# A change to a kernel

A Trainium2 kernel in Tile for eight cores. Each change is traced through the code before it is run; then its result is given, and at the end why.

## The inputs

From the reference program:

~~~python
D_MODEL = 1024
BATCH = 1
SEQ = 1024
DEPTH = 2
MIX_WIDTH = D_MODEL
ATT_WIDTH = MIX_WIDTH // 2
FOURIER_WIDTH = MIX_WIDTH - ATT_WIDTH
N_HEADS = 8
HEAD_DIM = ATT_WIDTH // (2 * N_HEADS)
V_HEAD_DIM = 2 * HEAD_DIM
N_FGROUPS = 4
FGROUP_DIM = FOURIER_WIDTH // N_FGROUPS
IN_COLS = 3 * ATT_WIDTH + FOURIER_WIDTH
D_FF = ((8 * D_MODEL + 3 * 256 - 1) // (3 * 256)) * 256
Q_BLOCK = 128
LN_EPS = 1e-5
SUBLN_EPS = 1e-5
ALPHA = (2.0 * DEPTH) ** 0.25
BETA = (8.0 * DEPTH) ** -0.25
LAMBDA_STD = 0.1
kernel_name = 'hymba_diffattn_fnet_deepnorm_encoder'
_drawn_inputs = setup_float32
def setup_float32(seed: int = 0) -> dict:
    key = jax.random.key(0)
    ks = jax.random.split(key, 16)
    f32 = jnp.float32
    nrm = lambda k, shape: jax.random.normal(k, shape, f32)
    return {
        'x': nrm(ks[0], (BATCH, SEQ, D_MODEL)),
        'ln_in_g': 1.0 + 0.01 * nrm(ks[1], (D_MODEL,)),
        'ln_in_b': 0.01 * nrm(ks[2], (D_MODEL,)),
        'w_in': nrm(ks[3], (DEPTH, D_MODEL, IN_COLS)) * D_MODEL ** -0.5,
        'lam_params': LAMBDA_STD * nrm(ks[4], (DEPTH, 4, HEAD_DIM)),
        'subln_g': 1.0 + 0.01 * nrm(ks[5], (DEPTH, V_HEAD_DIM)),
        'w_f': nrm(ks[6], (DEPTH, N_FGROUPS, FGROUP_DIM, FGROUP_DIM)) * FGROUP_DIM ** -0.5,
        'b_f': 0.01 * nrm(ks[7], (DEPTH, FOURIER_WIDTH)),
        'w_o': nrm(ks[8], (DEPTH, MIX_WIDTH, D_MODEL)) * (MIX_WIDTH ** -0.5 * BETA),
        'ln1_g': 1.0 + 0.01 * nrm(ks[9], (DEPTH, D_MODEL)),
        'ln1_b': 0.01 * nrm(ks[10], (DEPTH, D_MODEL)),
        'w_gu': nrm(ks[11], (DEPTH, D_MODEL, 2 * D_FF)) * D_MODEL ** -0.5,
        'w_down': nrm(ks[12], (DEPTH, D_FF, D_MODEL)) * (D_FF ** -0.5 * BETA),
        'ln2_g': 1.0 + 0.01 * nrm(ks[13], (DEPTH, D_MODEL)),
        'ln2_b': 0.01 * nrm(ks[14], (DEPTH, D_MODEL)),
    }
def setup_float32(seed=0):
    import zlib
    import numpy as np
    out = dict(_drawn_inputs(seed))
    spreads = {}
    factors = {'ln_in_g': 4.741,
     'ln_in_b': 2.824,
     'lam_params': 4.736,
     'subln_g': 35.763,
     'b_f': 33.919,
     'ln1_g': 3.685,
     'ln1_b': 3.479,
     'ln2_g': 3.815,
     'ln2_b': 3.603}
    for name, (base, spread) in spreads.items():
        noise = np.random.default_rng([zlib.crc32(name.encode()), seed]).standard_normal(out[name].shape)
        drawn = base * np.exp(spread * noise) if base else spread * noise
        out[name] = __import__('jax').numpy.asarray(drawn.astype(out[name].dtype))
    for name, factor in factors.items():
        out[name] = (out[name] * factor).astype(out[name].dtype)
    return out
def setup_inputs():
    return {k: jnp.asarray(v).astype(jnp.bfloat16) for k, v in setup_float32(0).items()}
~~~

## The kernel

This version passes the check below.

~~~python
import math
import numpy as np
import concourse.bass as bass
from concourse import mybir
BF = mybir.dt.bfloat16
H = mybir.dt.float16
F = mybir.dt.float32
FR = mybir.dt.float32r
AF = mybir.ActivationFunctionType
OP = mybir.AluOpType
AX = mybir.AxisListType
GROUPS = [list(range(8))]
ALPHA = (2.0 * 2) ** 0.25
EPS = 1e-5
NB = 11
def input_shard_spec():
    eight = ("core_a", "core_b", "hbm")
    return {
        "x": (None, eight, None),
        "w_f": (None, ("core_a", "core_b"), None, "hbm"),
        "b_f": (None, eight),
    }
def _tables():
    n = np.arange(1024)
    tt = np.arange(512).reshape(256, 2).T.reshape(512)
    ang = 2 * np.pi * ((np.outer(n[:512], tt)) % 1024) / 1024
    cs = np.stack([np.cos(ang) / 32, np.sin(ang) / 32])
    cs = cs.reshape(2, 4, 128, 512).transpose(2, 0, 1, 3).reshape(128, 2 * 4 * 512)
    m = np.arange(128)
    ang = 2 * np.pi * ((np.outer(m, m)) % 128) / 128
    cc = np.stack([np.cos(ang), np.sin(ang)]).transpose(1, 0, 2).reshape(128, 256) / math.sqrt(128)
    alt = np.where(n % 2 == 0, 1.0, -1.0).reshape(8, 128).T / 32
    ident = np.eye(128)
    small = np.concatenate([cc, ident, alt], 1).astype(np.float16)
    slopes = 2.0 ** -np.arange(1, 9)
    aug = np.zeros((8, 3, 2, 1024), np.float32)
    for c in range(8):
        s = slopes[c]
        aug[c, 0, 0] = s * n
        aug[c, 0, 1] = 1
        aug[c, 1, 0] = -1
        aug[c, 1, 1] = s * n
        aug[c, 2, 0] = 1
        aug[c, 2, 1] = -s * n
    d = -2.0 * np.maximum(m[None, :] - m[:, None], 0)
    diag = np.stack([s * d for s in slopes]).astype(np.float16)
    return cs.astype(np.float16), small, aug, diag, ident.astype(np.float32)
def kernel(tc, ins, outs):
    nc = tc.nc
    V, S, G, T = nc.vector, nc.scalar, nc.gpsimd, nc.tensor
    cs_np, small_np, aug_np, diag_np, ident_np = _tables()
    cs_d = nc.inline_tensor(cs_np, name="cs_tab")
    small_d = nc.inline_tensor(small_np, name="small_tab")
    aug_d = nc.inline_tensor(aug_np, name="aug_tab")
    diag_d = nc.inline_tensor(diag_np, name="diag_tab")
    ident_d = nc.inline_tensor(ident_np, name="ident_tab")
    pid = nc.sync.partition_id()
    from contextlib import ExitStack
    with ExitStack() as es:
        cp = es.enter_context(tc.sbuf_pool(name="const", bufs=1))
        wp = es.enter_context(tc.sbuf_pool(name="wring", bufs=NB))
        ap = es.enter_context(tc.sbuf_pool(name="acts", bufs=1))
        tp = es.enter_context(tc.sbuf_pool(name="tmp", bufs=3))
        pp = es.enter_context(tc.psum_pool(name="ps", bufs=1))
        def bank(tag, bufs, dt=F, cols=512):
            return pp.tile([128, cols], dt, tag=tag, bufs=bufs, name="ps" + tag)
        bS = lambda: bank("S", 3, F, 1024)
        bC = lambda: bank("C", 2)
        bCh = lambda: bank("C", 2, H, 1024)
        xt = cp.tile([128, 1024], BF, name="xt")
        nc.sync.dma_start(out=xt[:], in_=ins["x"][0])
        ident32 = cp.tile([128, 128], F, name="ident32")
        nc.scalar.dma_start(out=ident32[:], in_=ident_d[:, :])
        prow = cp.tile([88, 128], BF, name="prow")
        lnv = [ins["ln_in_g"], ins["ln_in_b"]]
        for k in range(2):
            nc.scalar.dma_start(out=prow[8 * k:8 * k + 8, :], in_=lnv[k].rearrange("(a p) -> a p", p=128))
        nm = ["ln1_g", "ln1_b", "ln2_g", "ln2_b"]
        for k, n in enumerate(nm):
            nc.scalar.dma_start(out=prow[16 + 16 * k:32 + 16 * k, :], in_=ins[n].rearrange("l (a p) -> (l a) p", p=128))
        nc.scalar.dma_start(out=prow[80:82, 0:64], in_=ins["subln_g"][:, :])
        nc.scalar.dma_start(out=prow[80:82, 64:128], in_=ins["b_f"][:, :])
        nc.scalar.dma_start(out=prow[82:84, 0:64], in_=ins["b_f"][:, :])
        small = cp.tile([128, 392], H, name="small")
        pieces = {}
        gate = [None]
        def dma(out, in_):
            d = nc.sync.dma_start(out=out, in_=in_)
            if gate[0] is not None:
                tc.add_manual_dep(d.ins, gate[0].ins.name, mybir.DependencyInfo(mybir.DependencyClass.Sync, mybir.DependencyReason.DATA), reason="gate")
            return d
        def wtile(key):
            t = wp.tile([128, 4096], BF, tag="w", name="w")
            pieces[key] = t
            return t
        def load_in(l):
            w = ins["w_in"][l].rearrange("(k p) n -> p k n", p=128)
            for half, c0 in (("vu", 1024), ("qk", 0)):
                for q in range(2):
                    t = wtile((l, half, q))
                    dma(out=t[:].rearrange("p (k n) -> p k n", k=4), in_=w[:, 4 * q:4 * q + 4, c0:c0 + 1024])
        def load_o(l):
            wa = ins["w_o"][l, 0:512].rearrange("(r p) n -> p r n", p=64)
            wf = ins["w_o"][l, 512:1024].rearrange("(r p) n -> p r n", p=64)
            for q in range(2):
                t = wtile((l, "o", q))
                tv = t[:].rearrange("p (k n) -> p k n", k=4)
                dma(out=tv[0:64], in_=wa[:, 4 * q:4 * q + 4, :])
                dma(out=tv[64:128], in_=wf[:, 4 * q:4 * q + 4, :])
        def load_ffn(l, lo_=0, hi_=17):
            wg = ins["w_gu"][l].rearrange("(k p) n -> p k n", p=128)
            wd = ins["w_down"][l].rearrange("(k p) n -> p k n", p=128)
            def gu(j):
                t = wtile((l, "gu", j))
                tv = t[:].rearrange("p (k n) -> p k n", k=8)
                dma(out=tv[:, :, 0:256], in_=wg[:, :, 256 * j:256 * j + 256])
                dma(out=tv[:, :, 256:512], in_=wg[:, :, 2816 + 256 * j:2816 + 256 * j + 256])
            def dn(i):
                t = wtile((l, "dn", i))
                n = min(4, 22 - 4 * i)
                dma(out=t[:, 0:n * 1024].rearrange("p (k n) -> p k n", k=n), in_=wd[:, 4 * i:4 * i + n, :])
            seq = []
            for i in range(6):
                seq += [(gu, j) for j in (2 * i, 2 * i + 1) if j < 11] + [(dn, i)]
            for f, i in seq[lo_:hi_]:
                f(i)
        load_in(0)
        nc.sync.dma_start(out=small[:], in_=small_d[:, :])
        lamt = cp.tile([128, 256], BF, name="lamt")
        nc.sync.dma_start(out=lamt[:], in_=ins["lam_params"].rearrange("l a d -> (l a d)").unsqueeze(0).to_broadcast([128, 256]))
        wf_sb = cp.tile([128, 2, 64], BF, name="wf_sb")
        nc.sync.dma_start(out=wf_sb[:], in_=ins["w_f"].rearrange("l o c d -> c (l o) d"))
        Q = cp.tile([128, 1024], FR, name="Q")
        KL = cp.tile([128, 1024], FR, name="KL")
        KR = cp.tile([128, 1024], FR, name="KR")
        for i, t in enumerate((Q, KL, KR)):
            for b in (32, 96):
                nc.sync.dma_start(out=t[b:b + 2, :].bitcast(F), in_=aug_d[bass.ds(pid, 1), i].rearrange("o r n -> (o r) n"))
        D = cp.tile([128, 128], H, name="D")
        nc.sync.dma_start(out=D[:], in_=diag_d[bass.ds(pid, 1)].rearrange("o r n -> (o r) n"))
        CS = cp.tile([128, 2, 4, 512], H, name="CS")
        nc.sync.dma_start(out=CS[:].rearrange("p a k n -> p (a k n)"), in_=cs_d[:, :])
        bc = {}
        bcsrc = {"in_g": ins["ln_in_g"][:], "in_b": ins["ln_in_b"][:]}
        for l in range(2):
            for n in nm:
                bcsrc[f"{n}{l}"] = ins[n][l]
        def load_bc(*keys):
            for key in keys:
                t = ap.tile([128, 1024], BF, tag="bc", bufs=4, name="bc")
                nc.sync.dma_start(out=t[:], in_=bcsrc[key].unsqueeze(0).to_broadcast([128, 1024]))
                bc[key] = t
        load_bc("in_g", "in_b")
        ident16 = small[:, 256:384]
        cch = small[:, 0:256].rearrange("p (a c) -> p a c", a=2)
        alt = small[:, 384:392]
        nhalf = cp.tile([128, 8], F, name="nhalf")
        G.memset(nhalf[:], -0.5)
        v_sb = cp.tile([128, 8, 64], H, name="v_sb")
        u_sb = cp.tile([128, 8, 128], H, name="u_sb")
        mixR = cp.tile([128, 8, 128], H, name="mixR")
        qsc = cp.tile([128, 1], F, name="qsc")
        V.memset(qsc[0:64, :], 32.0 ** -0.5)
        V.memset(qsc[64:128, :], 1.0)
        prow32 = cp.tile([88, 128], F, name="prow32")
        V.memset(prow32[:], 0.0)
        V.tensor_copy(prow32[0:82, :], prow[0:82, :])
        V.tensor_copy(prow32[64:84, 0:64], prow[64:84, 0:64])
        pps = bC()
        T.transpose(pps[:, 0:88], prow32[:], ident32[0:88, 0:88])
        pT = cp.tile([128, 88], F, name="pT")
        V.tensor_copy(pT[:], pps[:, 0:88])
        def pcol(key):
            if key == "in":
                return 0, 8
            n, l = key
            b = 16 if n == "ln1" else 48
            return b + 8 * l, b + 16 + 8 * l
        def ln_stats(z):
            st = tp.tile([128, 2, 6], F, name="st")
            for i in range(2):
                V.bn_stats(out=st[:, i, :], in_=z[:, 512 * i:512 * i + 512])
            mv = tp.tile([128, 2], F, name="mv")
            V.bn_aggr(out=mv[:], in_=st[:])
            ve = tp.tile([128, 1], F, name="ve")
            V.tensor_scalar(out=ve[:], in0=mv[:, 1:2], scalar1=EPS, scalar2=None, op0=OP.add)
            rs = tp.tile([128, 1], F, name="rs")
            G.tensor_tensor(out=rs[:], in0=ve[:], in1=nhalf[:, 0:1], op=OP.pow)
            return mv, rs
        def norm_to(out, z, mv, rs, eng=None, sl=slice(None)):
            (eng or V).tensor_scalar(out=out[:, sl], in0=z[:, sl], scalar1=mv[:, 0:1], scalar2=rs[:], op0=OP.subtract, op1=OP.mult)
        def residual(t32, gk, bk):
            hres = ap.tile([128, 1024], F, tag="hres", bufs=2, name="hres")
            G.tensor_tensor(out=hres[:], in0=t32[:], in1=bc[gk][:], op=OP.mult)
            G.tensor_tensor(out=hres[:], in0=hres[:], in1=bc[bk][:], op=OP.add)
            return hres
        def to_inproj(z, key):
            mv, rs = ln_stats(z)
            t32 = ap.tile([128, 1024], F, name="t32")
            norm_to(t32, z, mv, rs)
            gc, bcl = pcol(key)
            hi = ap.tile([128, 8, 128], H, name="hi")
            lo = ap.tile([128, 8, 128], H, name="lo")
            v32 = ap.tile([128, 8, 128], F, name="v32")
            pst = bS()
            for half in range(2):
                ps = pst[:, 512 * half:512 * half + 512]
                for k in range(4):
                    kt = 4 * half + k
                    T.transpose(ps[:, 128 * k:128 * k + 128], t32[:, 128 * kt:128 * kt + 128], ident32[:])
                for k in range(4):
                    kt = 4 * half + k
                    src = ps[:, 128 * k:128 * k + 128]
                    S.activation(hi[:, kt, :], src, AF.Identity, scale=pT[:, gc + kt:gc + kt + 1], bias=pT[:, bcl + kt:bcl + kt + 1])
                    V.tensor_scalar(out=v32[:, kt, :], in0=src, scalar1=pT[:, gc + kt:gc + kt + 1], scalar2=pT[:, bcl + kt:bcl + kt + 1], op0=OP.mult, op1=OP.add)
                V.tensor_tensor(out=lo[:, 4 * half:4 * half + 4, :], in0=v32[:, 4 * half:4 * half + 4, :], in1=hi[:, 4 * half:4 * half + 4, :], op=OP.subtract)
            return hi, lo, t32
        def inproj(l, hi, lo):
            pvu = bS()
            pv, pu = pvu[:, 0:512], pvu[:, 512:1024]
            for kt in range(8):
                w = pieces[(l, "vu", kt // 4)][:].rearrange("p (k n) -> p k n", k=4)
                for i, p in enumerate((pv, pu)):
                    T.matmul(p, lhsT=hi[:, kt, :], rhs=w[:, kt % 4, 512 * i:512 * i + 512], start=kt == 0, stop=kt == 7)
            vs = ap.tile([128, 8, 64], H, name="vs")
            us = ap.tile([128, 8, 128], H, name="us")
            S.activation(vs[:], pv.rearrange("p (s d) -> p s d", s=8), AF.Copy)
            usv = us[:].rearrange("p (g h) c -> p g h c", h=2)
            puv = pu.rearrange("p (g c) -> p g c", g=4)
            V.tensor_copy(usv[:, :, 0, :], puv)
            S.activation(usv[:, :, 1, :], puv, AF.Copy)
            qk = ap.tile([128, 8, 128], FR, name="qk")
            pqk = bS()
            banks = [pqk[:, 0:512], pqk[:, 512:1024]]
            for x, src in enumerate((hi, lo)):
                for s in range(8):
                    p = banks[s // 4]
                    o = 128 * (s % 4)
                    for kt in range(8):
                        w = pieces[(l, "qk", kt // 4)][:].rearrange("p (k n) -> p k n", k=4)
                        for side in range(2):
                            T.matmul(
                                p[64 * side:64 * side + 64, o:o + 128],
                                lhsT=w[:, kt % 4, 512 * side + 64 * s:512 * side + 64 * s + 64],
                                rhs=src[:, kt, :],
                                start=(x == 0 and s % 4 == 0 and kt == 0),
                                stop=(x == 1 and s % 4 == 3 and kt == 7),
                                skip_group_check=True,
                            )
            S.activation(qk[:, 0:4, :].rearrange("p s r -> p (s r)"), banks[0], AF.Copy, scale=qsc[:])
            V.tensor_scalar(out=qk[:, 4:8, :].rearrange("p s r -> p (s r)"), in0=banks[1], scalar1=qsc[:], scalar2=None, op0=OP.mult)
            return vs, us, qk
        def a2a_in(vs, us, qk):
            pat = "R p S f -> S p R f"
            v3 = lambda t, b: t[b:b + 32, :].rearrange("p (r f) -> p r f", r=8)
            with tc.collective(replica_groups=GROUPS, shared_outs=[v_sb[:], u_sb[:], Q[:], KL[:], KR[:]], sems=2) as cc:
                n = cc.remote_dma_broadcast_einops(u_sb[:], us[:], remote_sem=cc.sems[0], rearrange=pat)
                n += cc.remote_dma_broadcast_einops(v_sb[:], vs[:], remote_sem=cc.sems[0], rearrange=pat)
                cc.wait_inc(cc.sems[0], n, acquire=[v_sb[:], u_sb[:]])
                n = 0
                for c in range(2):
                    n += cc.remote_dma_broadcast_einops(v3(Q, 64 * c), qk[32 * c:32 * c + 32], remote_sem=cc.sems[1], rearrange=pat)
                    for kk in (KL, KR):
                        n += cc.remote_dma_broadcast_einops(v3(kk, 64 * c), qk[64 + 32 * c:96 + 32 * c], remote_sem=cc.sems[1], rearrange=pat)
                cc.wait_inc(cc.sems[1], n, acquire=[Q[:], KL[:], KR[:]])
                return cc.last_trigger
        def fourier_weights(l):
            ab = ap.tile([128, 2, 128], H, tag="ab", bufs=2, name="ab")
            ps = bC()
            for i in range(2):
                T.matmul(ps[:, 64 * i:64 * i + 64], lhsT=cch[:, i, :], rhs=wf_sb[:, l, :], start=True, stop=True)
            for i in range(2):
                V.tensor_copy(ab[:, 0, 64 * i:64 * i + 64], ps[:, 0:64])
                V.tensor_scalar(out=ab[:, 1, 64 * i:64 * i + 64], in0=ps[:, 64:128], scalar1=2.0 * i - 1, scalar2=None, op0=OP.mult)
            return ab
        def attention(l, ab, mixT):
            st = {}
            def fourier_g():
                uf = ap.tile([128, 2, 4, 128], H, name="uf")
                V.tensor_tensor(out=uf[:, 0], in0=u_sb[:, 0:4, :], in1=u_sb[:, 4:8, :], op=OP.add)
                V.tensor_tensor(out=uf[:, 1], in0=u_sb[:, 0:4, :], in1=u_sb[:, 4:8, :], op=OP.subtract)
                g = ap.tile([128, 2, 512], H, name="g")
                g5 = tp.tile([128, 1], H, name="g5")
                pg = bS()
                for a in range(2):
                    for e in range(2):
                        for kt in range(4):
                            o = 512 * a + 256 * e
                            T.matmul(pg[:, o:o + 256], lhsT=uf[:, e, kt, :], rhs=CS[:, a, kt, 256 * e:256 * e + 256], start=e == 0 and kt == 0, stop=e == 1 and kt == 3, skip_group_check=True)
                    if a == 0:
                        S.activation(g[:, a, :], pg[:, 0:512], AF.Copy)
                    else:
                        V.tensor_copy(g[:, a, :], pg[:, 512:1024])
                p5 = bC()
                for kt in range(4):
                    T.matmul(p5[:, 0:1], lhsT=uf[:, 0, kt, :], rhs=alt[:, kt:kt + 1], start=kt == 0, stop=kt == 3)
                V.tensor_copy(g5[:], p5[:, 0:1])
                st["g"] = g, g5
            def fourier_y():
                g, g5 = st["g"]
                py, p6 = bC(), bC()
                for a in range(2):
                    T.matmul(py[:], lhsT=ab[:, a, :], rhs=g[:, a, :], start=a == 0, stop=a == 1)
                T.matmul(p6[:, 0:1], lhsT=ab[:, 0, :], rhs=g5[:], start=True, stop=True)
                b0, b1 = pT[0:64, 82 + l:83 + l], pT[64:128, 80 + l:81 + l]
                m = mixT[64:128].rearrange("p s r -> p (s r)")
                S.activation(m[:, 0:512].rearrange("p (j e) -> p e j", e=2), py[0:64, :].rearrange("p (e j) -> p e j", e=2), AF.Identity, bias=b0)
                S.activation(m[:, 1022:512:-2], py[64:128, 1:256], AF.Identity, bias=b1)
                S.activation(m[:, 1023:512:-2], py[64:128, 256:512], AF.Identity, bias=b1)
                S.activation(m[:, 512:513], p6[64:128, 0:1], AF.Identity, bias=b1)
            def scores(t):
                bs = [bS(), bS()]
                q = slice(128 * t, 128 * t + 128)
                for c in range(2):
                    T.matmul(bs[c][:, q], lhsT=ident16, rhs=D[:], start=True, stop=False, skip_group_check=True)
                for h in range(2):
                    lo_, hi_, mid = 512 * h, 512 * h + 512, 128 * t + 128
                    seg = []
                    if mid > lo_:
                        seg.append((KL, lo_, min(hi_, mid)))
                    if mid < hi_:
                        seg.append((KR, max(lo_, mid), hi_))
                    for i, (kk, a, b) in enumerate(seg):
                        for c in range(2):
                            T.matmul(
                                bs[c][:, a:b],
                                lhsT=Q[64 * c:64 * c + 34, q],
                                rhs=kk[64 * c:64 * c + 34, a:b],
                                start=i == 0 and t // 4 != h,
                                stop=i == len(seg) - 1,
                                skip_group_check=True,
                            )
                st["s", t] = bs
            def soft(t, c):
                if c == 0:
                    st["p", t] = ap.tile([128, 2, 1024], H, tag="P", bufs=3, name="P")
                    st["nm", t] = tp.tile([128, 2], F, name="nm")
                    st["l", t] = tp.tile([128, 2], F, name="l")
                bs, nm, ls = st["s", t], st["nm", t], st["l", t]
                V.tensor_reduce(out=nm[:, c:c + 1], in_=bs[c][:], axis=AX.X, op=OP.max, negate=True)
                S.activation(st["p", t][:, c, :], bs[c][:], AF.Exp, bias=nm[:, c:c + 1], accum_out=ls[:, c:c + 1])
            def coef(t):
                ls = st["l", t]
                r1 = tp.tile([128, 1], F, name="r1")
                V.reciprocal(r1[:], ls[:, 1:2])
                nq = tp.tile([128, 1], F, name="nq")
                V.scalar_tensor_tensor(out=nq[:], in0=ls[:, 0:1], scalar=neglam[:, l:l + 1], in1=r1[:], op0=OP.mult, op1=OP.mult)
                dg = tp.tile([128, 128], H, name="dg")
                V.tensor_scalar(out=dg[:], in0=ident16, scalar1=nq[:], scalar2=None, op0=OP.mult)
                e = tp.tile([128, 1], F, name="e")
                V.tensor_scalar(out=e[:], in0=ls[:, 0:1], scalar1=ls[:, 0:1], scalar2=EPS, op0=OP.mult, op1=OP.mult)
                st["dg", t], st["e", t] = dg, e
            def at(t, half):
                if half == 0:
                    st["a", t] = ap.tile([128, 8, 128], H, tag="AT", bufs=2, name="AT")
                P = st["p", t]
                ps = bC()
                for k in range(4):
                    kt = 4 * half + k
                    for c, rhs in enumerate((ident16, st["dg", t][:])):
                        T.matmul(ps[:, 128 * k:128 * k + 128], lhsT=P[:, c, 128 * kt:128 * kt + 128], rhs=rhs, start=k == 0 and c == 0, stop=k == 3 and c == 1, skip_group_check=True)
                S.activation(st["a", t][:, 4 * half:4 * half + 4, :].rearrange("p k q -> p (k q)"), ps[:], AF.Copy)
            def pv(t):
                ps = bC()
                for kt in range(8):
                    T.matmul(ps[:, 0:64], lhsT=st["a", t][:, kt, :], rhs=v_sb[:, kt, :], start=kt == 0, stop=kt == 7)
                ss = tp.tile([128, 1], F, name="ss")
                junk = tp.tile([128, 64], F, name="junk")
                S.activation(junk[:], ps[:, 0:64], AF.Square, accum_out=ss[:])
                ve = tp.tile([128, 1], F, name="ve2")
                V.scalar_tensor_tensor(out=ve[:], in0=ss[:], scalar=1.0 / 64, in1=st["e", t][:], op0=OP.mult, op1=OP.add)
                rs = tp.tile([128, 1], F, name="rs2")
                G.tensor_tensor(out=rs[:], in0=ve[:], in1=nhalf[:, 0:1], op=OP.pow)
                if t % 2 == 0:
                    st["on", t // 2] = tp.tile([128, 2, 64], H, name="on")
                st["pv", t] = ps, rs
            def fin(t):
                ps, rs = st["pv", t]
                V.tensor_scalar(out=st["on", t // 2][:, t % 2, :], in0=ps[:, 0:64], scalar1=rs[:], scalar2=None, op0=OP.mult)
            def oT(j):
                ps = bCh()
                for t in range(2):
                    T.transpose(ps[0:64, 128 * t:128 * t + 128], st["on", j][:, t, :], ident16)
                S.activation(mixT[0:64, 2 * j:2 * j + 2, :].rearrange("p s r -> p (s r)"), ps[0:64, 0:256], AF.Copy, scale=gsub[:, l:l + 1])
            E = mybir.EngineType
            with tc.manual_schedule(engines={E.PE, E.Activation, E.DVE}):
                fourier_g()
                for n in range(11):
                    if 0 <= n - 2 < 8:
                        pv(n - 2)
                    if n < 8:
                        scores(n)
                        soft(n, 0)
                    if n == 0:
                        fourier_y()
                    if 0 <= n - 2 < 8:
                        fin(n - 2)
                    if 0 <= n - 1 < 8:
                        at(n - 1, 0)
                    if n < 8:
                        soft(n, 1)
                        coef(n)
                    if 0 <= n - 1 < 8:
                        at(n - 1, 1)
                    if n >= 4 and n % 2 == 0:
                        oT((n - 4) // 2)
        def oproj(l, hres, mixT):
            pat = "R p S f -> S p R f"
            with tc.collective(replica_groups=GROUPS, shared_outs=[mixR[:]], sems=1) as cc:
                n = cc.remote_dma_broadcast_einops(mixR[64:128], mixT[64:128], remote_sem=cc.sems[0], rearrange=pat)
                n += cc.remote_dma_broadcast_einops(mixR[0:64], mixT[0:64], remote_sem=cc.sems[0], rearrange=pat)
                cc.wait_inc(cc.sems[0], n, acquire=[mixR[:]])
            zs = ap.tile([128, 1024], F, tag="zs", bufs=1, name="zs")
            zp = bS()
            for half in range(2):
                z = zp[:, 512 * half:512 * half + 512]
                for r in range(8):
                    w = pieces[(l, "o", r // 4)][:].rearrange("p (k n) -> p k n", k=4)
                    T.matmul(z, lhsT=mixR[:, r, :], rhs=w[:, r % 4, 512 * half:512 * half + 512], start=r == 0, stop=r == 7)
                sl = slice(512 * half, 512 * half + 512)
                V.scalar_tensor_tensor(out=zs[:, sl], in0=hres[:, sl], scalar=ALPHA, in1=z, op0=OP.mult, op1=OP.add)
            return zs
        def ffn(l, zs):
            mv, rs = ln_stats(zs)
            t16 = ap.tile([128, 1024], H, name="t16")
            norm_to(t16, zs, mv, rs)
            t32 = ap.tile([128, 1024], F, name="t32")
            norm_to(t32, zs, mv, rs, eng=G)
            gc, bcl = pcol(("ln1", l))
            ps = bCh()
            for kt in range(8):
                T.transpose(ps[:, 128 * kt:128 * kt + 128], t16[:, 128 * kt:128 * kt + 128], ident16)
            h1T = ap.tile([128, 8, 128], H, name="h1T")
            for kt in range(8):
                g_, b_ = pT[:, gc + kt:gc + kt + 1], pT[:, bcl + kt:bcl + kt + 1]
                src = ps[:, 128 * kt:128 * kt + 128]
                if kt % 2 == 0:
                    S.activation(h1T[:, kt, :], src, AF.Identity, scale=g_, bias=b_)
                else:
                    V.tensor_scalar(out=h1T[:, kt, :], in0=src, scalar1=g_, scalar2=b_, op0=OP.mult, op1=OP.add)
            hres = residual(t32, f"ln1_g{l}", f"ln1_b{l}")
            accp = bS()
            acc = [accp[:, 0:512], accp[:, 512:1024]]
            gb = [bS(), bS()]
            def gu(j):
                p = gb[j // 2 % 2][:, 512 * (j % 2):512 * (j % 2) + 512]
                w = pieces[(l, "gu", j)][:].rearrange("p (k n) -> p k n", k=8)
                for kt in range(8):
                    T.matmul(p, lhsT=h1T[:, kt, :], rhs=w[:, kt, :], start=kt == 0, stop=kt == 7)
                th = tp.tile([128, 256], F, name="th")
                S.activation(th[:], p[:, 0:256], AF.Tanh, scale=0.5)
                x1 = tp.tile([128, 256], F, name="x1")
                V.scalar_tensor_tensor(out=x1[:], in0=th[:], scalar=1.0, in1=p[:, 0:256], op0=OP.add, op1=OP.mult)
                act = tp.tile([128, 256], H, name="act")
                V.scalar_tensor_tensor(out=act[:], in0=x1[:], scalar=0.5, in1=p[:, 256:512], op0=OP.mult, op1=OP.mult)
                return act
            def down(j, act):
                ps = bCh()
                for i in range(2):
                    T.transpose(ps[:, 128 * i:128 * i + 128], act[:, 128 * i:128 * i + 128], ident16)
                aT = tp.tile([128, 256], H, name="aT")
                S.activation(aT[:], ps[:, 0:256], AF.Copy)
                for i in range(2):
                    kt = 2 * j + i
                    w = pieces[(l, "dn", kt // 4)][:].rearrange("p (k n) -> p k n", k=4)
                    for half in range(2):
                        T.matmul(acc[half], lhsT=aT[:, 128 * i:128 * i + 128], rhs=w[:, kt % 4, 512 * half:512 * half + 512], start=kt == 0, stop=kt == 21)
            prev = None
            for j in range(11):
                a = gu(j)
                if prev is not None:
                    down(j - 1, prev)
                prev = a
            down(10, prev)
            zs2 = ap.tile([128, 1024], F, tag="zs", bufs=1, name="zs")
            for half in range(2):
                sl = slice(512 * half, 512 * half + 512)
                V.scalar_tensor_tensor(out=zs2[:, sl], in0=hres[:, sl], scalar=ALPHA, in1=acc[half], op0=OP.mult, op1=OP.add)
            return zs2
        hi, lo, t32 = to_inproj(xt, "in")
        lsum = cp.tile([128, 4], F, name="lsum")
        lprod = cp.tile([128, 4, 32], F, name="lprod")
        lv = lamt[:].rearrange("p (m k d) -> p m k d", m=4, k=2)
        V.tensor_tensor(out=lprod[:], in0=lv[:, :, 0, :], in1=lv[:, :, 1, :], op=OP.mult)
        V.tensor_reduce(out=lsum[:], in_=lprod[:], axis=AX.X, op=OP.add)
        lexp = cp.tile([128, 2, 2], F, name="lexp")
        S.activation(lexp[:].rearrange("p a b -> p (a b)"), lsum[:], AF.Exp)
        neglam = cp.tile([128, 2], F, name="neglam")
        V.tensor_tensor(out=neglam[:], in0=lexp[:, :, 1], in1=lexp[:, :, 0], op=OP.subtract)
        gsub = cp.tile([64, 2], F, name="gsub")
        for l in range(2):
            li = 0.8 - 0.6 * math.exp(-0.3 * l)
            V.tensor_scalar(out=neglam[:, l:l + 1], in0=neglam[:, l:l + 1], scalar1=-li, scalar2=None, op0=OP.add)
            V.tensor_scalar(out=gsub[:, l:l + 1], in0=pT[0:64, 80 + l:81 + l], scalar1=1.0 - li, scalar2=None, op0=OP.mult)
        abs_ = [fourier_weights(l) for l in range(2)]
        for l in range(2):
            vs, us, qk = inproj(l, hi, lo)
            gate[0] = a2a_in(vs, us, qk)
            if l == 0:
                load_o(0)
                load_ffn(0)
            else:
                load_ffn(1, 4, 17)
            gate[0] = None
            hres = residual(t32, *(("ln2_g0", "ln2_b0") if l else ("in_g", "in_b")))
            load_bc(f"ln1_g{l}", f"ln1_b{l}")
            mixT = ap.tile([128, 8, 128], H, name="mixT")
            attention(l, abs_[l], mixT)
            zs = oproj(l, hres, mixT)
            if l == 0:
                load_in(1)
                load_o(1)
                load_ffn(1, 0, 4)
            load_bc(f"ln2_g{l}", f"ln2_b{l}")
            zs2 = ffn(l, zs)
            if l == 0:
                hi, lo, t32 = to_inproj(zs2, ("ln2", 0))
        mv, rs = ln_stats(zs2)
        t32 = ap.tile([128, 1024], F, name="t32")
        norm_to(t32, zs2, mv, rs)
        yo = ap.tile([128, 1024], BF, name="yo")
        ov = outs[0][0].rearrange("(r p) f -> p r f", p=128)
        evs = [wp.tile([128, 4096], BF, tag="w", name="w") for _ in range(2)]
        evs = [t[:].rearrange("p (r f) -> p r f", r=8) for t in evs]
        with tc.collective(replica_groups=GROUPS, shared_outs=evs, sems=2) as cc:
            for h in range(2):
                sl = slice(512 * h, 512 * h + 512)
                V.tensor_tensor(out=t32[:, sl], in0=t32[:, sl], in1=bc["ln2_g1"][:, sl], op=OP.mult)
                V.tensor_tensor(out=yo[:, sl], in0=t32[:, sl], in1=bc["ln2_b1"][:, sl], op=OP.add)
                n = cc.remote_dma_broadcast_einops(evs[h], yo[:, sl], remote_sem=cc.sems[h], repeat="R p f -> S p R f")
                cc.wait_inc(cc.sems[h], n, acquire=[evs[h]])
                nc.sync.dma_start(out=ov[:, :, sl], in_=evs[h])
~~~

## The check

Each version is built for the chip and then run in the instruction-level simulator with its race detector on. The run must end, and the outputs must be finite and agree with the reference within bounds. A version can fail by a data race, a semaphore race, a deadlock, NaN or inf, wrong values, a read of memory that it has not written, or a refusal by the build. The simulator fills memory that was never written with NaN and refuses most reads of bytes that still belong to an earlier tile. Tile gives a tile its slot at its first write; tiles of one tag take their slots in the order in which the code first writes them, while other ready work may be reordered; a deadlock over slots is found when the kernel is built.

## Change 1, to the kernel above

~~~diff
--- before.py
+++ after.py
@@ -55,18 +55,34 @@
     diag_d = nc.inline_tensor(diag_np, name="diag_tab")
     ident_d = nc.inline_tensor(ident_np, name="ident_tab")
     pid = nc.sync.partition_id()
-    from contextlib import ExitStack
+    from contextlib import ExitStack, contextmanager
     with ExitStack() as es:
         cp = es.enter_context(tc.sbuf_pool(name="const", bufs=1))
         wp = es.enter_context(tc.sbuf_pool(name="wring", bufs=NB))
         ap = es.enter_context(tc.sbuf_pool(name="acts", bufs=1))
         tp = es.enter_context(tc.sbuf_pool(name="tmp", bufs=3))
-        pp = es.enter_context(tc.psum_pool(name="ps", bufs=1))
-        def bank(tag, bufs, dt=F, cols=512):
-            return pp.tile([128, cols], dt, tag=tag, bufs=bufs, name="ps" + tag)
-        bS = lambda: bank("S", 3, F, 1024)
-        bC = lambda: bank("C", 2)
-        bCh = lambda: bank("C", 2, H, 1024)
+        pp = es.enter_context(tc.psum_pool(name="psc", bufs=1))
+        cur = [None]
+        def bank(pool, tag, bufs, dt=F, cols=512):
+            return pool.tile([128, cols], dt, tag=tag, bufs=bufs, name="ps" + tag)
+        def bA():
+            return bank(cur[0], "A", 3)
+        def bB():
+            return bank(cur[0], "B", 3)
+        def bS():
+            return bank(cur[0], "S", 3, F, 1024)
+        def bC():
+            return bank(pp, "C", 2)
+        def bCh():
+            return bank(pp, "C", 2, H, 1024)
+        def phase(name):
+            @contextmanager
+            def f():
+                with tc.psum_pool(name=name, bufs=1) as p:
+                    cur[0] = p
+                    yield
+                cur[0] = None
+            return f()
         xt = cp.tile([128, 1024], BF, name="xt")
         nc.sync.dma_start(out=xt[:], in_=ins["x"][0])
         ident32 = cp.tile([128, 128], F, name="ident32")
@@ -202,9 +218,8 @@
             hi = ap.tile([128, 8, 128], H, name="hi")
             lo = ap.tile([128, 8, 128], H, name="lo")
             v32 = ap.tile([128, 8, 128], F, name="v32")
-            pst = bS()
             for half in range(2):
-                ps = pst[:, 512 * half:512 * half + 512]
+                ps = bB()
                 for k in range(4):
                     kt = 4 * half + k
                     T.transpose(ps[:, 128 * k:128 * k + 128], t32[:, 128 * kt:128 * kt + 128], ident32[:])
@@ -216,22 +231,20 @@
                 V.tensor_tensor(out=lo[:, 4 * half:4 * half + 4, :], in0=v32[:, 4 * half:4 * half + 4, :], in1=hi[:, 4 * half:4 * half + 4, :], op=OP.subtract)
             return hi, lo, t32
         def inproj(l, hi, lo):
-            pvu = bS()
-            pv, pu = pvu[:, 0:512], pvu[:, 512:1024]
+            pv, pu = bA(), bA()
             for kt in range(8):
                 w = pieces[(l, "vu", kt // 4)][:].rearrange("p (k n) -> p k n", k=4)
                 for i, p in enumerate((pv, pu)):
-                    T.matmul(p, lhsT=hi[:, kt, :], rhs=w[:, kt % 4, 512 * i:512 * i + 512], start=kt == 0, stop=kt == 7)
+                    T.matmul(p[:], lhsT=hi[:, kt, :], rhs=w[:, kt % 4, 512 * i:512 * i + 512], start=kt == 0, stop=kt == 7)
             vs = ap.tile([128, 8, 64], H, name="vs")
             us = ap.tile([128, 8, 128], H, name="us")
-            S.activation(vs[:], pv.rearrange("p (s d) -> p s d", s=8), AF.Copy)
+            S.activation(vs[:], pv[:].rearrange("p (s d) -> p s d", s=8), AF.Copy)
             usv = us[:].rearrange("p (g h) c -> p g h c", h=2)
-            puv = pu.rearrange("p (g c) -> p g c", g=4)
+            puv = pu[:].rearrange("p (g c) -> p g c", g=4)
             V.tensor_copy(usv[:, :, 0, :], puv)
             S.activation(usv[:, :, 1, :], puv, AF.Copy)
             qk = ap.tile([128, 8, 128], FR, name="qk")
-            pqk = bS()
-            banks = [pqk[:, 0:512], pqk[:, 512:1024]]
+            banks = [bB(), bB()]
             for x, src in enumerate((hi, lo)):
                 for s in range(8):
                     p = banks[s // 4]
@@ -247,8 +260,8 @@
                                 stop=(x == 1 and s % 4 == 3 and kt == 7),
                                 skip_group_check=True,
                             )
-            S.activation(qk[:, 0:4, :].rearrange("p s r -> p (s r)"), banks[0], AF.Copy, scale=qsc[:])
-            V.tensor_scalar(out=qk[:, 4:8, :].rearrange("p s r -> p (s r)"), in0=banks[1], scalar1=qsc[:], scalar2=None, op0=OP.mult)
+            S.activation(qk[:, 0:4, :].rearrange("p s r -> p (s r)"), banks[0][:], AF.Copy, scale=qsc[:])
+            V.tensor_scalar(out=qk[:, 4:8, :].rearrange("p s r -> p (s r)"), in0=banks[1][:], scalar1=qsc[:], scalar2=None, op0=OP.mult)
             return vs, us, qk
         def a2a_in(vs, us, qk):
             pat = "R p S f -> S p R f"
@@ -281,33 +294,33 @@
                 V.tensor_tensor(out=uf[:, 1], in0=u_sb[:, 0:4, :], in1=u_sb[:, 4:8, :], op=OP.subtract)
                 g = ap.tile([128, 2, 512], H, name="g")
                 g5 = tp.tile([128, 1], H, name="g5")
-                pg = bS()
                 for a in range(2):
+                    pg = bC()
                     for e in range(2):
                         for kt in range(4):
-                            o = 512 * a + 256 * e
+                            o = 256 * e
                             T.matmul(pg[:, o:o + 256], lhsT=uf[:, e, kt, :], rhs=CS[:, a, kt, 256 * e:256 * e + 256], start=e == 0 and kt == 0, stop=e == 1 and kt == 3, skip_group_check=True)
                     if a == 0:
-                        S.activation(g[:, a, :], pg[:, 0:512], AF.Copy)
+                        S.activation(g[:, a, :], pg[:], AF.Copy)
                     else:
-                        V.tensor_copy(g[:, a, :], pg[:, 512:1024])
-                p5 = bC()
+                        V.tensor_copy(g[:, a, :], pg[:])
+                p5 = bS()
                 for kt in range(4):
                     T.matmul(p5[:, 0:1], lhsT=uf[:, 0, kt, :], rhs=alt[:, kt:kt + 1], start=kt == 0, stop=kt == 3)
                 V.tensor_copy(g5[:], p5[:, 0:1])
-                st["g"] = g, g5
+                st["g"] = g, g5, p5
             def fourier_y():
-                g, g5 = st["g"]
-                py, p6 = bC(), bC()
+                g, g5, p6 = st["g"]
+                py = bC()
                 for a in range(2):
                     T.matmul(py[:], lhsT=ab[:, a, :], rhs=g[:, a, :], start=a == 0, stop=a == 1)
-                T.matmul(p6[:, 0:1], lhsT=ab[:, 0, :], rhs=g5[:], start=True, stop=True)
+                T.matmul(p6[:, 512:513], lhsT=ab[:, 0, :], rhs=g5[:], start=True, stop=True)
                 b0, b1 = pT[0:64, 82 + l:83 + l], pT[64:128, 80 + l:81 + l]
                 m = mixT[64:128].rearrange("p s r -> p (s r)")
                 S.activation(m[:, 0:512].rearrange("p (j e) -> p e j", e=2), py[0:64, :].rearrange("p (e j) -> p e j", e=2), AF.Identity, bias=b0)
                 S.activation(m[:, 1022:512:-2], py[64:128, 1:256], AF.Identity, bias=b1)
                 S.activation(m[:, 1023:512:-2], py[64:128, 256:512], AF.Identity, bias=b1)
-                S.activation(m[:, 512:513], p6[64:128, 0:1], AF.Identity, bias=b1)
+                S.activation(m[:, 512:513], p6[64:128, 512:513], AF.Identity, bias=b1)
             def scores(t):
                 bs = [bS(), bS()]
                 q = slice(128 * t, 128 * t + 128)
@@ -341,14 +354,12 @@
                 S.activation(st["p", t][:, c, :], bs[c][:], AF.Exp, bias=nm[:, c:c + 1], accum_out=ls[:, c:c + 1])
             def coef(t):
                 ls = st["l", t]
-                r1 = tp.tile([128, 1], F, name="r1")
-                V.reciprocal(r1[:], ls[:, 1:2])
                 nq = tp.tile([128, 1], F, name="nq")
-                V.scalar_tensor_tensor(out=nq[:], in0=ls[:, 0:1], scalar=neglam[:, l:l + 1], in1=r1[:], op0=OP.mult, op1=OP.mult)
+                G.tensor_scalar(out=nq[:], in0=ls[:, 0:1], scalar1=neglam[:, l:l + 1], scalar2=ls[:, 1:2], op0=OP.mult, op1=OP.divide)
                 dg = tp.tile([128, 128], H, name="dg")
-                V.tensor_scalar(out=dg[:], in0=ident16, scalar1=nq[:], scalar2=None, op0=OP.mult)
+                G.tensor_scalar(out=dg[:], in0=ident16, scalar1=nq[:], scalar2=None, op0=OP.mult)
                 e = tp.tile([128, 1], F, name="e")
-                V.tensor_scalar(out=e[:], in0=ls[:, 0:1], scalar1=ls[:, 0:1], scalar2=EPS, op0=OP.mult, op1=OP.mult)
+                G.tensor_scalar(out=e[:], in0=ls[:, 0:1], scalar1=ls[:, 0:1], scalar2=EPS, op0=OP.mult, op1=OP.mult)
                 st["dg", t], st["e", t] = dg, e
             def at(t, half):
                 if half == 0:
@@ -359,24 +370,27 @@
                     kt = 4 * half + k
                     for c, rhs in enumerate((ident16, st["dg", t][:])):
                         T.matmul(ps[:, 128 * k:128 * k + 128], lhsT=P[:, c, 128 * kt:128 * kt + 128], rhs=rhs, start=k == 0 and c == 0, stop=k == 3 and c == 1, skip_group_check=True)
-                S.activation(st["a", t][:, 4 * half:4 * half + 4, :].rearrange("p k q -> p (k q)"), ps[:], AF.Copy)
+                out = st["a", t][:, 4 * half:4 * half + 4, :].rearrange("p k q -> p (k q)")
+                if half == 0:
+                    S.activation(out, ps[:], AF.Copy)
+                else:
+                    V.tensor_copy(out, ps[:])
             def pv(t):
                 ps = bC()
                 for kt in range(8):
                     T.matmul(ps[:, 0:64], lhsT=st["a", t][:, kt, :], rhs=v_sb[:, kt, :], start=kt == 0, stop=kt == 7)
+                o = tp.tile([128, 64], F, name="o")
+                S.activation(o[:], ps[:, 0:64], AF.Copy)
                 ss = tp.tile([128, 1], F, name="ss")
                 junk = tp.tile([128, 64], F, name="junk")
                 S.activation(junk[:], ps[:, 0:64], AF.Square, accum_out=ss[:])
                 ve = tp.tile([128, 1], F, name="ve2")
-                V.scalar_tensor_tensor(out=ve[:], in0=ss[:], scalar=1.0 / 64, in1=st["e", t][:], op0=OP.mult, op1=OP.add)
+                G.tensor_scalar(out=ve[:], in0=ss[:], scalar1=1.0 / 64, scalar2=st["e", t][:], op0=OP.mult, op1=OP.add)
                 rs = tp.tile([128, 1], F, name="rs2")
                 G.tensor_tensor(out=rs[:], in0=ve[:], in1=nhalf[:, 0:1], op=OP.pow)
                 if t % 2 == 0:
                     st["on", t // 2] = tp.tile([128, 2, 64], H, name="on")
-                st["pv", t] = ps, rs
-            def fin(t):
-                ps, rs = st["pv", t]
-                V.tensor_scalar(out=st["on", t // 2][:, t % 2, :], in0=ps[:, 0:64], scalar1=rs[:], scalar2=None, op0=OP.mult)
+                G.tensor_scalar(out=st["on", t // 2][:, t % 2, :], in0=o[:], scalar1=rs[:], scalar2=None, op0=OP.mult)
             def oT(j):
                 ps = bCh()
                 for t in range(2):
@@ -386,15 +400,16 @@
             with tc.manual_schedule(engines={E.PE, E.Activation, E.DVE}):
                 fourier_g()
                 for n in range(11):
+                    if n < 8:
+                        scores(n)
+                    if n == 0:
+                        fourier_y()
+                    if n >= 4 and n % 2 == 0:
+                        oT((n - 4) // 2)
                     if 0 <= n - 2 < 8:
                         pv(n - 2)
                     if n < 8:
-                        scores(n)
                         soft(n, 0)
-                    if n == 0:
-                        fourier_y()
-                    if 0 <= n - 2 < 8:
-                        fin(n - 2)
                     if 0 <= n - 1 < 8:
                         at(n - 1, 0)
                     if n < 8:
@@ -402,8 +417,6 @@
                         coef(n)
                     if 0 <= n - 1 < 8:
                         at(n - 1, 1)
-                    if n >= 4 and n % 2 == 0:
-                        oT((n - 4) // 2)
         def oproj(l, hres, mixT):
             pat = "R p S f -> S p R f"
             with tc.collective(replica_groups=GROUPS, shared_outs=[mixR[:]], sems=1) as cc:
@@ -411,14 +424,13 @@
                 n += cc.remote_dma_broadcast_einops(mixR[0:64], mixT[0:64], remote_sem=cc.sems[0], rearrange=pat)
                 cc.wait_inc(cc.sems[0], n, acquire=[mixR[:]])
             zs = ap.tile([128, 1024], F, tag="zs", bufs=1, name="zs")
-            zp = bS()
             for half in range(2):
-                z = zp[:, 512 * half:512 * half + 512]
+                z = bB()
                 for r in range(8):
                     w = pieces[(l, "o", r // 4)][:].rearrange("p (k n) -> p k n", k=4)
-                    T.matmul(z, lhsT=mixR[:, r, :], rhs=w[:, r % 4, 512 * half:512 * half + 512], start=r == 0, stop=r == 7)
+                    T.matmul(z[:], lhsT=mixR[:, r, :], rhs=w[:, r % 4, 512 * half:512 * half + 512], start=r == 0, stop=r == 7)
                 sl = slice(512 * half, 512 * half + 512)
-                V.scalar_tensor_tensor(out=zs[:, sl], in0=hres[:, sl], scalar=ALPHA, in1=z, op0=OP.mult, op1=OP.add)
+                V.scalar_tensor_tensor(out=zs[:, sl], in0=hres[:, sl], scalar=ALPHA, in1=z[:], op0=OP.mult, op1=OP.add)
             return zs
         def ffn(l, zs):
             mv, rs = ln_stats(zs)
@@ -439,14 +451,12 @@
                 else:
                     V.tensor_scalar(out=h1T[:, kt, :], in0=src, scalar1=g_, scalar2=b_, op0=OP.mult, op1=OP.add)
             hres = residual(t32, f"ln1_g{l}", f"ln1_b{l}")
-            accp = bS()
-            acc = [accp[:, 0:512], accp[:, 512:1024]]
-            gb = [bS(), bS()]
+            acc = [bB(), bB()]
             def gu(j):
-                p = gb[j // 2 % 2][:, 512 * (j % 2):512 * (j % 2) + 512]
+                p = bA()
                 w = pieces[(l, "gu", j)][:].rearrange("p (k n) -> p k n", k=8)
                 for kt in range(8):
-                    T.matmul(p, lhsT=h1T[:, kt, :], rhs=w[:, kt, :], start=kt == 0, stop=kt == 7)
+                    T.matmul(p[:], lhsT=h1T[:, kt, :], rhs=w[:, kt, :], start=kt == 0, stop=kt == 7)
                 th = tp.tile([128, 256], F, name="th")
                 S.activation(th[:], p[:, 0:256], AF.Tanh, scale=0.5)
                 x1 = tp.tile([128, 256], F, name="x1")
@@ -464,7 +474,7 @@
                     kt = 2 * j + i
                     w = pieces[(l, "dn", kt // 4)][:].rearrange("p (k n) -> p k n", k=4)
                     for half in range(2):
-                        T.matmul(acc[half], lhsT=aT[:, 128 * i:128 * i + 128], rhs=w[:, kt % 4, 512 * half:512 * half + 512], start=kt == 0, stop=kt == 21)
+                        T.matmul(acc[half][:], lhsT=aT[:, 128 * i:128 * i + 128], rhs=w[:, kt % 4, 512 * half:512 * half + 512], start=kt == 0, stop=kt == 21)
             prev = None
             for j in range(11):
                 a = gu(j)
@@ -475,8 +485,10 @@
             zs2 = ap.tile([128, 1024], F, tag="zs", bufs=1, name="zs")
             for half in range(2):
                 sl = slice(512 * half, 512 * half + 512)
-                V.scalar_tensor_tensor(out=zs2[:, sl], in0=hres[:, sl], scalar=ALPHA, in1=acc[half], op0=OP.mult, op1=OP.add)
+                V.scalar_tensor_tensor(out=zs2[:, sl], in0=hres[:, sl], scalar=ALPHA, in1=acc[half][:], op0=OP.mult, op1=OP.add)
             return zs2
+        es2 = ExitStack()
+        es2.enter_context(phase("pin"))
         hi, lo, t32 = to_inproj(xt, "in")
         lsum = cp.tile([128, 4], F, name="lsum")
         lprod = cp.tile([128, 4, 32], F, name="lprod")
@@ -505,7 +517,10 @@
             hres = residual(t32, *(("ln2_g0", "ln2_b0") if l else ("in_g", "in_b")))
             load_bc(f"ln1_g{l}", f"ln1_b{l}")
             mixT = ap.tile([128, 8, 128], H, name="mixT")
-            attention(l, abs_[l], mixT)
+            es2.close()
+            with phase("patt"):
+                attention(l, abs_[l], mixT)
+            es2.enter_context(phase("pmm"))
             zs = oproj(l, hres, mixT)
             if l == 0:
                 load_in(1)
@@ -515,6 +530,7 @@
             zs2 = ffn(l, zs)
             if l == 0:
                 hi, lo, t32 = to_inproj(zs2, ("ln2", 0))
+        es2.close()
         mv, rs = ln_stats(zs2)
         t32 = ap.tile([128, 1024], F, name="t32")
         norm_to(t32, zs2, mv, rs)
~~~

### Trace

1. Hunks in order.
 - Pools: `"ps"` becomes a permanent `"psc"` with tag C, and `phase(name)` opens a PSUM pool held in `cur[0]` with tags A (3), B (3) or S (3 of 1024 fp32).
 - `to_inproj`: `ps = bB()` per half replaces halves of one S tile.
 - `inproj`: `pv, pu = bA(), bA()` and `banks = [bB(), bB()]`.
 - `fourier_g`: `pg = bC()` per `a`, `p5 = bS()`. `fourier_y`: p6 is column 512 of the p5 tile.
 - `coef`: all three results move to GpSimd; `r1` goes.
 - `at`: half 1 is copied by VectorE. `pv`: a new fp32 copy `o`; `ve`, `on` on GpSimd; `fin` goes.
 - Loop: `scores`, `fourier_y`, `oT`, `pv`, `soft` reordered.
 - `oproj`, `ffn`: B and A tiles. Main: phases `pin` and `pmm` through `es2`, `patt` through `with`.

2. PSUM space. C is 2 × 2 KiB: `[128, 512]` fp32 and `[128, 1024]` fp16 are both 2048 bytes. `pin` and `pmm` hold A 3 × 2 KiB and B 3 × 2 KiB, 12 KiB. `patt` holds S 3 × 4 KiB, 12 KiB. Each phase sums with C to 16384 bytes, the 16 KiB per partition that the Trainium skill's PSUM page states. Exactly 8 banks, provided that only one phase is open at a time.

3. Is only one open, and is `cur[0]` ever None at a call? `pin` is entered before `to_inproj(xt, "in")` and covers `inproj(0)`. Then `es2.close()`, `with phase("patt")`, `es2.enter_context(phase("pmm"))`. `pmm` covers `oproj(0)`, `ffn(0)`, `to_inproj(zs2, ...)` and, in trip l=1, `inproj(1)`; then it closes and `patt`, `pmm` open again. The last `es2.close()` follows the loop, after which nothing takes PSUM. `cur[0] = None` runs on the exit of the old pool, before the next phase sets it. An `ExitStack` may be entered again after `close()`. `pps = bC()` and `fourier_weights` use `pp`, so need no phase. Pools close last-in first-out above `psc`.

4. Does any tile outlive its phase? `hi`, `lo`, `t32`, `qk`, `vs`, `us` are SBUF tiles from `ap`. `banks` is read by the two `qk` evacuations inside `inproj`. `acc` is read into `zs2` inside `ffn`. `p5` and `bs` are last read inside `attention`. No PSUM tile is read after its pool closes. The next pool's first writes on those banks wait for the earlier tiles' releases, and those releases depend only on instructions earlier in the code. No cycle is available there.

5. B slots. `pin`: to_inproj takes slots 0, 1; `banks` take 2, 0. Slot 0 is free after the ScalarE and VectorE reads of half 0. `pmm`: `z` takes 0, 1; `acc` 2, 0; to_inproj 1, 2, the last after `zs2` half 0 has read `acc[0]`; `banks` take 0, 1. `acc[0]` and `acc[1]` are live through all 11 `down` trips while no other B is requested. A: `gu(j)` rotates three; `gu(3)` reuses the bank of `gu(0)` after `act` is formed. In `pmm` A then serves `inproj(1)`. All earlier readers precede in code.

6. S slots in the manually ordered PE, ScalarE and VectorE streams. Tile k: p5 is 0, s(n,c) is 1+2n+c, and k waits for k−3. s(0,0) and s(0,1) take slots 1, 2 with p5 still alive. s(1,0) waits for p5, whose last reader is `S.activation(m[:, 512:513], p6[...])` in `fourier_y` at n=0: issued before. s(1,1) waits for s(0,0), freed by soft(0,0). At n=4, s(4,0) waits for s(2,1) and s(4,1) for s(3,0), both finished by code at n=2 and n=3. At n=7, s(5,1) and s(6,0). No forward wait. The move of `scores` ahead of `pv` therefore does not block.

7. Could p6 disturb p5? p5 uses column 0, first bank; p6 uses `[:, 512:513]`, byte 2048, the second bank. Its `start=True` clears bits only in that bank. `g5` is read from the first by VectorE. No shared bank. What is read, `p6[64:128, 512:513]`, is the column written.

8. `pg` in one C bank: for e=0 the first matmul has start and clears the bank; for e=1 columns 256:512 have clear bits, so kt=0 overwrites and kt=1..3 add. All 512 columns are written before `pg[:]` is copied. C order: pg0, pg1, py (waits for the ScalarE copy of pg0), at(0,0), at(0,1), then from n=2 pv, at, at, with oT from n=4. Each C user is evacuated in its own function; a pair of C tiles is never awaited by something later in the same stream.

9. Does `oT` now run before its input is written? n=4: oT(0) needs tiles 0 and 1, from pv(0) at n=2 and pv(1) at n=3. n=10: oT(3) needs 6 and 7, from n=8 and n=9. n=4, 6, 8, 10 give all four. `on` has 3 buffers; on(3), first written at pv(6), n=8, waits for oT(0) at n=4. It is also in time.

10. GpSimd operands. `ls`, `neglam`, `ident16`, `ss`, `e`, `o`, `rs` are SBUF tiles; the PSUM `ps` reaches GpSimd only through `o` and `ss`, both written by ScalarE. This meets the skill's rule that GpSimd cannot touch PSUM. `nq` = l0·neglam / l1 equals the old l0·neglam·(1/l1). `ve` = ss/64 + e, and `on` = o·rs, as before. Scalars are `[128, 1]` fp32 or immediates. The skill does not say whether `OP.divide` is accepted on GpSimd, nor whether an immediate `scalar1` goes with a pointer `scalar2`; the kernel already runs `OP.pow` there, and nothing printed contradicts either. A residue of risk stays here.

11. Buffers of the moved work. l(t+3) is written at n=t+3, after coef(t) by code. e(t), 3 buffers, is read by pv(t) at n=t+2, before e(t+3). dg(t) is read by at(t,·) at n=t+1. AT(t+2), at n=t+3, follows pv(t) at n=t+2. GpSimd is outside the manual order, but each wait points to earlier code. Removing `fin` leaves no reader of `st["pv"]`. Consecutive GpSimd steps stay on the same partitions, and semaphores come from Tile.

12. Does anything read before write? `neglam` and `gsub` are formed before the loop. `st["g"]` is now a triple and is unpacked as three. `acc[half][:]`, `z[:]` and `banks[i][:]` are tiles indexed consistently. SBUF grows by 3 × 256 bytes for `o`, less `r1`; with a ring of 88 KiB and the rest near 110 KiB, the total is around 199 KiB of about 208.

13. PSUM bank conflicts: the old paired halves become separate one-bank tiles, and readers and PE writers of one tile are ordered by Tile's tracking. `at` half 1 on VectorE reads a different C slot from half 0 on ScalarE.

14. Weighing: no fault was found. The riskiest access is the p5/p6 tile holding an S slot across `scores(0)`; it is closed because three S buffers cover p5 and both `bs`, and `fourier_y` precedes `scores(1)`. The GpSimd divide is the remaining doubt, a build refusal if anything. The forecast is a pass.

Verdict before the run: it passes the check (chance of passing: 85 in 100).

### Result

The version was refused by the build.

~~~text
AssertionError: tensor_scalar on nc.gpsimd: op0=mult and op1=divide must each be one of bypass, add, subtract, mult, max, min, is_equal, is_gt, is_ge, is_le, is_lt, the Pool engine's TENSOR_SCALAR op set (neuron-cc: NCC_IXCG966 "Instruction engine check failed (Pool)"; a bit-vector op pair is a Vector-engine-only form there, NCC_IBIR766). not_equal and the bit-vector ops run on nc.vector.tensor_scalar; divide, pow, mod and abs_max on neither engine's tensor_scalar
~~~

## Trying a fix

The message names one call: `tensor_scalar` on `nc.gpsimd` with `op0=mult` and `op1=divide`. Only the new `nq` line in `coef` has that pair. The change replaced `V.reciprocal` and a VectorE `scalar_tensor_tensor` with it. The Pool set for this form holds mult but not divide, and the message says that neither engine's `tensor_scalar` takes divide. The `OP.pow` which step 10 used as precedent is in `G.tensor_tensor`, another form. The other new `G.tensor_scalar` calls, for `dg`, `e`, `ve` and `on`, use only mult and add, both listed. A repair can supply 1/l1 outside this form. Moving the line to VectorE keeps the refused divide. Restoring only `r1` by `V.reciprocal`, and multiplying by it on GpSimd, keeps the move of `nq`.

~~~diff
--- before.py
+++ after.py
@@ -355,6 +355,8 @@
             def coef(t):
                 ls = st["l", t]
+                r1 = tp.tile([128, 1], F, name="r1")
+                V.reciprocal(r1[:], ls[:, 1:2])
                 nq = tp.tile([128, 1], F, name="nq")
-                G.tensor_scalar(out=nq[:], in0=ls[:, 0:1], scalar1=neglam[:, l:l + 1], scalar2=ls[:, 1:2], op0=OP.mult, op1=OP.divide)
+                G.tensor_scalar(out=nq[:], in0=ls[:, 0:1], scalar1=neglam[:, l:l + 1], scalar2=r1[:], op0=OP.mult, op1=OP.mult)
                 dg = tp.tile([128, 128], H, name="dg")
                 G.tensor_scalar(out=dg[:], in0=ident16, scalar1=nq[:], scalar2=None, op0=OP.mult)
~~~

Both operations are now mult, with two fp32 `[128, 1]` scalars, the operand form that `norm_to` already uses on GpSimd. The value is again l0·neglam·(1/l1). `r1` has three buffers: the one for t+3 waits for the GpSimd read at t, which depends only on earlier code, so no cycle arises. Its small space was in the passing kernel. The residue is a second refusal, most likely at `ve`, with immediate `scalar1` and pointer `scalar2`, or a hidden pool fault. Chance of passing: 85 in 100.

The patched version passed the check.

The run confirms that the refusal is gone, that no second fault was behind it, and that `ve`, with an immediate `scalar1` and a pointer `scalar2`, is accepted; the patched version was not run on a chip. The patch cures the fault for the check, since the refused operation no longer exists. It gives up one part of the change: the reciprocal and its tile `r1` are back, on VectorE.

## Why change 1 failed

The deciding rule comes from the build's message: a GpSimd `tensor_scalar` is accepted by its ops, each of which must belong to the set for that engine in that instruction form. Before the change these lines were protected because the quotient was a separate `V.reciprocal` followed by multiplications, so no `tensor_scalar` had to divide.

On a chip. The build refuses this version, so no program exists and nothing reaches a chip.

The trace in hindsight. Step 10 visited the line, doubted `OP.divide`, and kept only "A residue of risk", on the ground that "the kernel already runs `OP.pow` there". That precedent is a different instruction: `G.tensor_tensor(out=rs[:], in0=ve[:], in1=nhalf[:, 0:1], op=OP.pow)`. The op was thus judged by the engine alone, without regard to instruction form.

The printed code held a hint. The kernel before the change gives `nhalf` a tile of its own and uses `tensor_tensor` to raise to −0.5, and its division is a separate `V.reciprocal`; neither goes through `tensor_scalar`. That suggests the limit but does not prove it.

The step's other doubt, an immediate `scalar1` with a pointer `scalar2`, was harmless: the `ve` line keeps that form in the patched version, which passes. Step 14 named the right kind of failure, a build refusal, yet forecast a pass. The PSUM slot counts of steps 5 and 6 hold on recount.

To carry over. When arithmetic moves to another engine or another instruction form, check each ALU op against the set allowed for that engine in that form: `pow` in a GpSimd `tensor_tensor` is no evidence for `divide` in a GpSimd `tensor_scalar`.
